# A change to a kernel

A Trainium2 kernel in Tile. Each change is traced through the code before it is run; then its result is given, and at the end why.

## The inputs

From the reference program:

~~~python
D_MODEL = 1024
BATCH = 1
SEQ = 256
DEPTH = 2
N_MIXERS = 2
Q_BLOCK = 128
ROPE_THETA = 10000.0
NORM_EPS = 1e-6
DIFF_HEAD_DIM = 64
DIFF_HEADS = D_MODEL // (2 * DIFF_HEAD_DIM)
DIFF_QK_WIDTH = DIFF_HEADS * 2 * DIFF_HEAD_DIM
DIFF_V_DIM = 2 * DIFF_HEAD_DIM
DIFF_V_WIDTH = DIFF_HEADS * DIFF_V_DIM
MLA_NOPE = 128
MLA_ROPE = 64
MLA_QK_DIM = MLA_NOPE + MLA_ROPE
MLA_V = 128
MLA_HEADS = D_MODEL // MLA_V
MLA_Q_LORA = 3 * D_MODEL // 8
MLA_KV_LORA = D_MODEL // 4
MLA_A_WIDTH = MLA_Q_LORA + MLA_KV_LORA + MLA_ROPE
N_GROUPS = 8
EXPERTS_PER_GROUP = 8
N_EXPERTS = N_GROUPS * EXPERTS_PER_GROUP
TOP_K = 2
EXPERT_FF = D_MODEL // 4
DEPTH_2 = 1
HEAD_DIM = 64
N_HEADS_SWA = D_MODEL // (2 * HEAD_DIM)
N_KV_SWA = max(1, N_HEADS_SWA // 4)
N_HEADS_FOX = D_MODEL // (2 * HEAD_DIM)
WINDOW = 128
BLOCK = 128
D_FF = ((8 * D_MODEL // 3 + 127) // 128) * 128
CONV_WIDTH = 3
EPS = 1e-6
NEG = -1e30
Q_A = N_HEADS_SWA * HEAD_DIM
KV_A = N_KV_SWA * HEAD_DIM
F_B = N_HEADS_FOX
def setup_inputs(seed=0):
    out = dict(first_inputs(seed))
    for name, value in second_inputs(seed + 1).items():
        if name != "x":
            out[name + "_2"] = value
    return out
def setup_inputs(seed=0):
    import zlib
    import numpy as np
    out = dict(_drawn_inputs(seed))
    spreads = {}
    factors = {'diff_lambda_k2': 4.106,
     'mla_q_a_norm': 5.603,
     'mla_kv_a_norm': 2.992,
     'mla_q_norm': 7.694,
     'mla_k_norm': 5.313,
     'moe_b_group': 3.882,
     'moe_b_expert': 3.93,
     'b_ada_2': 3.371,
     'g_attn_2': 7.717,
     'b_f_2': 3.42,
     'sinks_2': 170.309,
     'g_mlp_2': 4.803,
     'conv_b_2': 8.0}
    for name, (base, spread) in spreads.items():
        noise = np.random.default_rng([zlib.crc32(name.encode()), seed]).standard_normal(out[name].shape)
        drawn = base * np.exp(spread * noise) if base else spread * noise
        out[name] = __import__('jax').numpy.asarray(drawn.astype(out[name].dtype))
    for name, factor in factors.items():
        out[name] = (out[name] * factor).astype(out[name].dtype)
    return out
~~~

## The kernel

This version passes the check below. Parts that the changes do not touch are left out, as marked.

~~~python
import math
from contextlib import ExitStack
import concourse.bass as bass
import concourse.tile as tile
from concourse import mybir
from concourse.bass import ds, ts
from concourse._compat import with_exitstack
F32 = mybir.dt.float32
F32R = mybir.dt.float32r
I32 = mybir.dt.int32
AF = mybir.ActivationFunctionType
ALU = mybir.AluOpType
AX = mybir.AxisListType
ET = mybir.EngineType
PSUM = bass.MemoryType.PSUM
P = 128
T = 2
D = 1024
KD = 8
EPS = 1e-6
NEG = -1e30
BIG = 1000.0
CAP = 32
REGIONS = 16
FF2 = 2816
NFF = 22
D_IN = 2312
C_ID, C_MASK, C_ROPE, C_US, C_UI, C_IOTA, C_DIST, C_N = 0, 128, 512, 768, 896, 1024, 1064, 1448
ROWS = (("attn_norm", 16), ("ffn_norm", 16), ("g_attn_2", 8), ("g_mlp_2", 8), ("c_2", 8), ("diff_subln", 1),
        ("mla_q_a_norm", 3), ("mla_kv_a_norm", 2), ("mla_q_nope", 1), ("mla_k_nope", 1))
BCS = (("lq1", 64), ("lk1", 64), ("lq2", 64), ("lk2", 64), ("dq", 64), ("dk", 64), ("mq", 64), ("mk", 64),
       ("rb0", 72), ("rb1", 72), ("bf", 8), ("sinks", 8))
def offsets(table):
    o, n = {}, 0
    for name, k in table:
        o[name] = n
        n += k
    return o, n
VR, NROWS = offsets(ROWS)
BC, NBC = offsets(BCS)
def dram(ap, offset, dims):
    return bass.AP(tensor=ap.tensor, offset=ap.offset + offset, ap=dims)
def view(t, shape):
    v = t[:, :math.prod(shape)]
    if len(shape) == 2:
        v = v.rearrange("p (a b) -> p a b", a=shape[0])
    elif len(shape) == 3:
        v = v.rearrange("p (a b c) -> p a b c", a=shape[0], b=shape[1])
    elif len(shape) == 4:
        v = v.rearrange("p (a b c d) -> p a b c d", a=shape[0], b=shape[1], c=shape[2])
    return v
class Regions:
    def __init__(self, nc, pool, plan):
        self.nc, self.pool, self.plan = nc, pool, plan
        self.pos = {key: i for i, (key, _, _) in enumerate(plan)}
        assert len(self.pos) == len(plan)
        self.free = list(range(REGIONS))
        self.keep = 0
        self.spare, self.turn = [], 0
        self.loaded = self.finished = 0
        self.tiles = {}
    def _tile(self, i, dt):
        return self.pool.tile([P, 2048], dt, tag=f"R{i}", name=f"R{i}")
    def take(self, shape, dt=F32):
        i = self.free.pop(0)
        self.keep = max(0, self.keep - 1)
        return view(self._tile(i, dt), shape), i
    def give(self, *ids):
        self.free.extend(ids)
        self.fill()
    def pieces(self, n):
        if n:
            self.spare = [self.free.pop(0) for _ in range(n)]
            self.keep = max(0, self.keep - n)
        else:
            ids, self.spare = self.spare, []
            self.give(*ids)
    def pair(self):
        n = len(self.spare)
        self.turn = (self.turn + 1) % (n + 2)
        return self._tile(self.spare[self.turn], F32R) if self.turn < n else None
    def want(self, n):
        self.keep = n
        self.fill()
    def fill(self):
        while self.loaded < len(self.plan) and len(self.free) > self.keep:
            key, shape, src = self.plan[self.loaded]
            i = self.free.pop(0)
            v = view(self._tile(i, F32), shape)
            if len(src) == 1:
                self.nc.sync.dma_start(v, src[0])
            else:
                for sub, s in src:
                    self.nc.sync.dma_start(v[sub], s)
            self.tiles[key] = (v, i)
            self.loaded += 1
    def get(self, key):
        return self.tiles[key][0]
    def done(self, *keys):
        for key in keys:
            assert self.pos[key] == self.finished, (key, self.finished)
            self.free.append(self.tiles.pop(key)[1])
            self.finished += 1
        self.fill()
def ada_plan(a, add, parts):
    for s in parts:
        for k in range(8):
            add(("ada", s, k), (2048,), dram(a["w_ada_2"], k * P * 6144 + 2048 * s, [[6144, P], [1, 2048]]))
            yield
    while True:
        yield
# ... lines 112 to 128 left out
    def add(key, shape, *src):
        plan.append((key, shape, src))
    def rows(name, w, ncol, k0, nk, c0, nc_):
        add(name, (nk, nc_), dram(w, k0 * P * ncol + c0, [[ncol, P], [P * ncol, nk], [1, nc_]]))
    for hf in range(2):
# ... lines 134 to 137 left out
    for _ in range(8):
# ... lines 139 to 178 left out
def staged(n, *stages):
    for step in range(n + len(stages) - 1):
        for s in reversed(range(len(stages))):
            if stages[s] is not None and 0 <= step - s < n:
                stages[s](step - s)
@with_exitstack
def tile_model(ctx: ExitStack, tc: tile.TileContext, a: dict, out: bass.AP, stop: int = 6):
    nc = tc.nc
    V, S, G, PE = nc.vector, nc.scalar, nc.gpsimd, nc.tensor
    cp = ctx.enter_context(tc.tile_pool(name="cp", bufs=1))
    sp = ctx.enter_context(tc.tile_pool(name="sp", bufs=1))
    rp = ctx.enter_context(tc.tile_pool(name="rp", bufs=1))
    pp = ctx.enter_context(tc.tile_pool(name="pp", bufs=1, space=PSUM))
    ctx.enter_context(tc.manual_schedule(engines={ET.SP}))
    def sb(shape, tag, bufs=1, dt=F32):
        return sp.tile(shape, dt, tag=tag, name=tag, bufs=bufs)
    def t2(shape):
        return view(sp.tile([P, 512], F32, tag="t2", name="t2", bufs=5), shape)
    def t15():
        return sp.tile([P, 384], F32, tag="t15", name="t15", bufs=8)
    def t1(shape, dt=F32):
        return view(sp.tile([P, 256], dt, tag="t1", name="t1", bufs=9), shape)
    def t4(shape, dt=F32):
        return view(sp.tile([P, 1024], dt, tag="t4", name="t4", bufs=4), shape)
    def phase(*shapes):
        room, o, out = sp.tile([P, 1152], F32, tag="phase", name="phase", bufs=1), 0, []
        for shape in shapes:
            out.append(view(room[:, o:], shape))
            o += math.prod(shape)
        assert o <= 1152
        return out
    def junk(shape):
        return view(sp.tile([P, 384], F32, tag="junk", name="junk", bufs=1), shape)
    def mm_ps():
        return pp.tile([P, 512], F32, tag="mm", name="mm", bufs=3)
    def ad_ps():
        return pp.tile([P, 512], F32, tag="ad", name="ad", bufs=1)
    def token_accs():
        return [[mm_ps(), mm_ps()], [mm_ps(), ad_ps()]]
    def sc_ps():
        return pp.tile([P, 512], F32, tag="sc", name="sc", bufs=2)
    def at_ps():
        return pp.tile([P, 512], F32, tag="at", name="at", bufs=2)
    x = cp.tile([P, T, D], F32, tag="x", name="x")
    for t in range(T):
        nc.sync.dma_start(x[:, t, :], dram(a["x"], t * P * D, [[D, P], [1, D]]))
    con = cp.tile([P, C_N], F32, tag="con", name="con")
# ... lines 226 to 228 left out
    bcs = cp.tile([P, NBC], F32, tag="bcs", name="bcs")
    ffng = cp.tile([P, 2, 8], F32, tag="ffng", name="ffng")
# ... lines 231 to 236 left out
    ident = con[:, C_ID:C_ID + P]
# ... lines 238 to 244 left out
    def bc(name, n):
        return bcs[:, BC[name]:BC[name] + n]
    one = cp.tile([P, 1], F32, tag="one", name="one")
    V.memset(one, 1.0)
    ones = one.to_broadcast([P, P])
    def exp_log():
        S.preload_act_table_set("natural_log_exp_and_others")
# ... lines 252 to 254 left out
    vT = cp.tile([P, NROWS], F32, tag="vT", name="vT")
    V.tensor_copy(vT, pt[:, :NROWS])
    def vcol(nm, n, off=0):
        return vT[:, VR[nm] + off:VR[nm] + off + n]
    def rsqrt(y, u):
        shp = list(y.shape)
        a1 = sp.tile(shp, F32, tag="rs_a", name="rs_a", bufs=4)
        S.activation(a1, u, AF.Ln)
        S.activation(y, a1, AF.Exp, scale=-0.5)
        a2 = sp.tile(shp, F32, tag="rs_b", name="rs_b", bufs=4)
        V.tensor_tensor(a2, y, y, op=ALU.mult)
        V.scalar_tensor_tensor(a2, a2, -0.5, u, op0=ALU.mult, op1=ALU.mult)
        V.scalar_tensor_tensor(y, a2, 1.5, y, op0=ALU.add, op1=ALU.mult)
# ... lines 268 to 273 left out
        V.tensor_tensor_reduce(out=t4((D,)), in0=x[:, 1, :], in1=x[:, 1, :], scale=1.0, scalar=0.0,
                               op0=ALU.mult, op1=ALU.add, accum_out=ss[:, 1:2])
# ... lines 276 to 280 left out
    def split(w):
        shape = tuple(w.shape[1:])
        room = reg.pair()
        if room is None:
            hi, lo = t4(shape, F32R), t4(shape, F32R)
        else:
            hi, lo = view(room[:, 0:1024], shape), view(room[:, 1024:2048], shape)
        S.activation(hi, w, AF.Copy)
        V.tensor_tensor(lo, w, hi.bitcast(F32), op=ALU.subtract)
        return hi, lo
    def split_to(hi, lo, src, scale=None):
        if scale is None:
            S.activation(hi, src, AF.Copy)
            V.tensor_tensor(lo, src, hi.bitcast(F32), op=ALU.subtract)
        else:
            S.activation(hi, src, AF.Copy, scale=scale)
            V.scalar_tensor_tensor(lo, src, scale, hi.bitcast(F32), op0=ALU.mult, op1=ALU.subtract)
    def mm3(acc, lt, rt, start, stop, **kw):
        PE.matmul(acc, lhsT=lt[0], rhs=rt[0], start=start, stop=False, **kw)
        PE.matmul(acc, lhsT=lt[0], rhs=rt[1], start=False, stop=False, **kw)
        PE.matmul(acc, lhsT=lt[1], rhs=rt[0], start=False, stop=stop, **kw)
    cs = cp.tile([P, 8], F32, tag="cs", name="cs")
    ca = vcol("c_2", 8)
    S.activation(cs, ca, AF.Exp, scale=-1.0)
    V.tensor_scalar(cs, cs, 1.0, None, op0=ALU.add)
    V.reciprocal(cs, cs)
    V.tensor_tensor(cs, cs, ca, op=ALU.mult)
    modT = cp.tile([P, 6, 8], F32, tag="modT", name="modT")
    garow = cp.tile([P, 512], F32, tag="garow", name="garow")
    class Ada:
        def __init__(self, *parts):
            self.todo = [(s, k) for s in parts for k in range(8)]
        def step(self, n=1):
            for s, k in self.todo[:n]:
                if k == 0:
                    self.acc = ad_ps()
                w = reg.get(("ada", s, k))
                for j in range(4):
# ... lines 319 to 325 left out
        def finish(self, s):
            adb = t2((512,))
            G.dma_start(adb, dram(a["b_ada_2"], 2048 * s, [[512, 4], [0, 32], [1, 512]]))
            row = t2((512,))
            V.tensor_tensor(row, self.acc, adb, op=ALU.add)
            if s:
                V.tensor_copy(garow[64 * s - 64:64 * s, :], row[64 * s - 64:64 * s, :])
            pt = at_ps()
            for c in range(4):
                PE.transpose(pt[:, ts(c, P)], row[:, ts(c, P)], ident)
            ptv = pt.rearrange("p (c j r) -> p c j r", c=4, j=4)
            for j in range(4):
                vec, k0 = 2 * s + j // 2, 4 * (j % 2)
                if vec not in (2, 5):
                    V.tensor_copy(modT[:, vec, k0:k0 + 4], ptv[:, :, j, 0])
    def gate_half(vec, hf):
        j = (0 if vec == 2 else 2) + hf
        pb = at_ps()
        PE.matmul(pb, lhsT=ident[:, 32 * j:32 * j + 1].to_broadcast([P, P]), rhs=garow, start=True, stop=True)
        g = t2((512,))
        S.activation(g, pb, AF.Copy)
        return g
    def transposed(src, evac):
        for kp in range(4):
            pt = at_ps()
            for k2 in range(2):
                for t in range(T):
                    PE.transpose(pt[:, 256 * k2 + 128 * t:256 * k2 + 128 * t + 128], src(t, 2 * kp + k2), ident)
            for k2 in range(2):
                evac(2 * kp + k2, pt[:, ts(k2, 256)])
    def gained_hT(src, gain, shift=None):
        hi, r0 = reg.take((KD, 256), F32R)
        lo, r1 = reg.take((KD, 256), F32R)
        def ev(k, ps):
            if shift is None:
                split_to(hi[:, k, :], lo[:, k, :], ps, gain[:, k:k + 1])
            else:
                m = t1((256,))
                V.tensor_scalar(m, ps, gain[:, k:k + 1], shift[:, k:k + 1], op0=ALU.mult, op1=ALU.add)
                split_to(hi[:, k, :], lo[:, k, :], m)
        transposed(src, ev)
        return (hi, lo), (r0, r1)
    def gemm_tok(hT, wkeys, ncol, evac, k0=0, beside=None):
# ... lines 369 to 371 left out
        for key, n in wkeys:
            w = reg.get(key)
            step = max(1, 1024 // ncol)
            for b in range(0, n, step):
                m = min(step, n - b)
                ws = split(w[:, b:b + m, :])
                for kk in range(m):
                    for t in range(T):
                        mm3(accs[t][:, :ncol], [z[:, k0 + k, ts(t, P)] for z in hT], [z[:, kk, :] for z in ws],
                            k == 0, k == nk - 1)
                    k += 1
# ... lines 383 to 387 left out
    def out_proj(oT, keys, gate=None):
        accs = token_accs()
        for kp in range(4):
            w = reg.get(keys[kp])
            for kk in range(2):
                k = 2 * kp + kk
                ws = split(w[:, kk, :])
                for t in range(T):
                    for hf in range(2):
                        mm3(accs[t][hf], [z[:, k, ts(t, P)] for z in oT], [z[:, ts(hf, 512)] for z in ws],
                            k == 0, k == 7)
            reg.done(keys[kp])
        add_to_x(accs, gate)
    def add_to_x(accs, gate):
        for hf in range(2):
            if gate is not None:
                g = gate_half(gate, hf)
            for t in range(T):
                xs = x[:, t, ts(hf, 512)]
                if gate is None:
                    V.tensor_tensor(xs, xs, accs[t][hf], op=ALU.add)
                else:
                    tmp = t2((512,))
                    V.tensor_tensor(tmp, accs[t][hf], g, op=ALU.mult)
                    V.tensor_tensor(xs, xs, tmp, op=ALU.add)
    def rope_tables(rt, gq, gk):
        for i, nm in enumerate((gq, gk)):
            g = bc(nm, 64)
            for t in range(T):
                V.tensor_tensor(rt[:, i, t, 0, :], ropec[:, t, 0, :], g, op=ALU.mult)
                V.tensor_tensor(rt[:, i, t, 1, 0:32], ropec[:, t, 1, 0:32], g[:, 32:64], op=ALU.mult)
                V.tensor_tensor(rt[:, i, t, 1, 32:64], ropec[:, t, 1, 32:64], g[:, 0:32], op=ALU.mult)
    def rope(dst, src, rt, i, t, n):
        ta = t2((n, 64))
        tb = t2((n, 64))
        V.tensor_tensor(ta, src, rt[:, i, t, 0:1, :].to_broadcast([P, n, 64]), op=ALU.mult)
        for hf in range(2):
            V.tensor_tensor(tb[:, :, 32 * hf:32 * hf + 32], src[:, :, 32 - 32 * hf:64 - 32 * hf],
                            rt[:, i, t, 1:2, 32 * hf:32 * hf + 32].to_broadcast([P, n, 32]), op=ALU.mult)
        G.tensor_tensor(dst, ta, tb, op=ALU.add)
    def softmax_scores(ps, dst, m0, m1, maxes):
        V.tensor_tensor_reduce(out=dst[:, 0:128], in0=ps[:, 0:128], in1=m0, scale=1.0, scalar=-3.0e38,
                               op0=ALU.add, op1=ALU.max, accum_out=maxes[0])
        V.tensor_tensor_reduce(out=dst[:, 128:384], in0=ps[:, 128:384], in1=m1, scale=1.0, scalar=-3.0e38,
                               op0=ALU.add, op1=ALU.max, accum_out=maxes[1])
    QT = ((0, slice(0, 128)), (1, slice(128, 384)))
    def probsT(pc):
        pt = at_ps()
        for b in range(3):
            PE.transpose(pt[:, ts(b, P)], pc[:, ts(b, P)], ident)
        pT = t15()
        S.activation(pT, pt[:, 0:384], AF.Copy)
        return pT
    def probs(ps, m0, m1, scale, negscale, sink=None):
# ... lines 442 to 449 left out
        elif isinstance(negscale, float):
            V.tensor_scalar(nm_, m, negscale, None, op0=ALU.mult)
        else:
            V.tensor_tensor(nm_, m, negscale, op=ALU.mult)
        for t, sl in QT:
            S.activation(pr[:, sl], pr[:, sl], AF.Exp, bias=nm_[:, t:t + 1],
                         scale=scale if isinstance(scale, float) else scale[:, t:t + 1], accum_out=l[:, t:t + 1])
        if sink is not None:
            es = sb([P, T], "at_es", 4)
# ... lines 459 to 465 left out
    def diff_attention():
# ... lines 467 to 470 left out
        V.tensor_scalar(epsp, u, EPS, None, op0=ALU.mult)
        rt, = phase((2, T, 2, 64))
        rope_tables(rt, "dq", "dk")
        lt = t1((2, 64))
        ls = sb([P, 2], "ls")
        nlam = cp.tile([P, 1], F32, tag="nlam", name="nlam")
        V.tensor_tensor(lt[:, 0, :], bc("lq1", 64), bc("lk1", 64), op=ALU.mult)
        V.tensor_tensor(lt[:, 1, :], bc("lq2", 64), bc("lk2", 64), op=ALU.mult)
        V.tensor_reduce(ls, lt, axis=AX.X, op=ALU.add)
# ... lines 480 to 484 left out
        held = [rv]
        oT = None
        state = {}
        for hf in range(2):
            qkreg, rqk = reg.take((2, T, 512))
            held.append(rqk)
            qk = {}
            for n_, nm in enumerate("qk"):
                dst = qkreg[:, n_].rearrange("p t (g d) -> p t g d", g=8)
                sums = sb([P, T, 8], "sums" + nm, 2)
                def ev(t, ps, n_=n_, dst=dst, sums=sums):
                    pv = ps.rearrange("p (g d) -> p g d", g=8)
                    sq = t2((8, 64))
                    S.activation(sq, pv, AF.Square)
                    V.tensor_reduce(sums[:, t, :], sq, axis=AX.X, op=ALU.add)
                    rope(dst[:, t], pv, rt, n_, t, 8)
                gemm_tok(hT, [(("diff", nm, hf, kh), 4) for kh in range(2)], 512, ev)
                uu = sb([P, T, 8], "uu" + nm, 2)
                V.scalar_tensor_tensor(uu, sums, 1.0 / 64, epsp[:, :, None].to_broadcast([P, T, 8]),
# ... lines 504 to 513 left out
            V.tensor_scalar(nqs, qk["q"][1], -0.125, None, op0=ALU.mult)
            v = vreg[:, hf]
            def evv(t, ps, v=v):
                S.activation(v[:, t, :], ps, AF.Copy, scale=rs[:, t:t + 1])
            gemm_tok(hT, [(("diff", "v", hf, kh), 4) for kh in range(2)], 512, evv)
            if hf == 0:
                o0, ro0 = reg.take((KD, 256), F32R)
                o1, ro1 = reg.take((KD, 256), F32R)
                oT = (o0, o1)
            else:
                reg.give(*hr, held.pop(1))
            def stage_a(hh, qd=qk["q"][0], kd=kd, qs=qs, nqs=nqs):
                qT = t1((256,))
                kT = t1((256,))
                pt = at_ps()
                for t in range(T):
                    PE.transpose(pt[:, ts(t, P)], qd[:, t, 2 * hh:2 * hh + 2, :].rearrange("p a b -> p (a b)"), ident)
                    PE.transpose(pt[:, 256 + 128 * t:384 + 128 * t],
                                 kd[:, t, 2 * hh:2 * hh + 2, :].rearrange("p a b -> p (a b)"), ident)
                S.activation(qT, pt[:, 0:256], AF.Copy)
                V.tensor_copy(kT, pt[:, 256:512])
                m = sb([P, T, 2], "m", 3)
# ... lines 536 to 559 left out
            def stage_b(hh, v=v):
                pc, l2 = state[hh]
                pT = probsT(pc)
                po = at_ps()
                vs = v[:, :, ts(hh, P)]
                PE.matmul(po[:, 0:128], lhsT=pT[:, 0:128], rhs=vs[:, 0, :], start=True, stop=True)
                PE.matmul(po[:, 128:256], lhsT=pT[:, 128:256], rhs=vs[:, 0, :], start=True, stop=False)
                PE.matmul(po[:, 128:256], lhsT=pT[:, 256:384], rhs=vs[:, 1, :], start=False, stop=True)
                so = sb([P, T], "so", 3)
                for t in range(T):
                    S.activation(junk((128,)), po[:, ts(t, P)], AF.Square, accum_out=so[:, t:t + 1])
                o = t1((T, 128))
                V.tensor_copy(o, po[:, 0:256].rearrange("p (t n) -> p t n", t=T))
                uo = sb([P, T], "uo", 3)
                V.scalar_tensor_tensor(uo, so, 1.0 / 128, l2[:, :, 0], op0=ALU.mult, op1=ALU.add)
                ro = sb([P, T], "ro", 3)
                rsqrt(ro, uo)
                state[hh] = (o, ro)
            def stage_c(hh, hf=hf):
                o, ro = state[hh]
                for t in range(T):
                    V.tensor_scalar(o[:, t, :], o[:, t, :], ro[:, t:t + 1], None, op0=ALU.mult)
                pt = at_ps()
                for t in range(T):
                    PE.transpose(pt[:, ts(t, P)], o[:, t, :], ident)
                h = 4 * hf + hh
                split_to(oT[0][:, h, :], oT[1][:, h, :], pt[:, 0:256], sub8)
            staged(4, stage_a, None, stage_b, stage_c)
        Ada(0).step(8)
# ... lines 589 to 592 left out
    def moe(i, held):
        reg.want(1)
        reg.give(*held)
        xT = [t4((4, 256)) for _ in range(2)]
        def ev(k, ps):
            dst = xT[k // 4][:, k % 4, :]
            if k % 2:
                S.activation(dst, ps, AF.Copy)
            else:
                V.tensor_copy(dst, ps)
        transposed(lambda t, k: x[:, t, ts(k, P)], ev)
# ... lines 604 to 608 left out
        for t in range(T):
            for k in range(KD):
                PE.matmul(plv[:, t, :], lhsT=xT[k // 4][:, k % 4, ts(t, P)], rhs=wr[:, k, :],
                          start=(k == 0), stop=(k == KD - 1))
        lg, em, sel, rk, wf = phase((T, 72), (T, 8, 8), (T, 64), (T, 64), (T, 64))
        for t in range(T):
            V.scalar_tensor_tensor(lg[:, t, :], plv[:, t, :], rs[:, t:t + 1], bc(f"rb{i}", 72),
                                   op0=ALU.mult, op1=ALU.add)
        h, rh = reg.take((T, KD, P))
        for t in range(T):
            S.activation(h[:, t].rearrange("p k q -> p q k"), x[:, t, :].rearrange("p (q k) -> p q k", k=8),
                         AF.Copy, scale=rs[:, t:t + 1])
        gl = lg[:, :, 0:8]
        el = lg[:, :, 8:72]
        io8b = iota[:, 32:40][:, None, :].to_broadcast([P, T, 8])
        gain = ffng[:, i, :]
        def b8(z):
            return z.to_broadcast([P, T, 8])
        def first_max(src, tag):
            mx = sb([P, T, 1], tag + "mx")
            V.tensor_reduce(mx, src, axis=AX.X, op=ALU.max)
            eq = sb([P, T, 8], tag + "eq")
            V.tensor_tensor(eq, src, b8(mx), op=ALU.is_equal)
            V.scalar_tensor_tensor(eq, eq, -100.0, io8b, op0=ALU.mult, op1=ALU.add)
            mi = sb([P, T, 1], tag + "mi")
            V.tensor_reduce(mi, eq, axis=AX.X, op=ALU.min)
            oh = sb([P, T, 8], tag + "oh")
            V.tensor_tensor(oh, eq, b8(mi), op=ALU.is_equal)
            return mx, oh
# ... lines 638 to 645 left out
        V.scalar_tensor_tensor(e2, o1, NEG, e1, op0=ALU.mult, op1=ALU.add)
        m2, o2 = first_max(e2, "b")
        o12 = sb([P, T, 8], "o12")
        V.tensor_tensor(o12, o1, o2, op=ALU.add)
        for t in range(T):
            V.tensor_tensor(sel[:, t].rearrange("p (g e) -> p g e", g=8), goh[:, t, :, None].to_broadcast([P, 8, 8]),
                            o12[:, t, None, :].to_broadcast([P, 8, 8]), op=ALU.mult)
        pk = at_ps()
        PE.matmul(pk[:, 0:128], lhsT=ustrict, rhs=sel.rearrange("p t e -> p (t e)"), start=True, stop=False,
                  skip_group_check=True)
        PE.matmul(pk[:, 64:128], lhsT=ones, rhs=sel[:, 0, :], start=False, stop=True, skip_group_check=True)
        pc = at_ps()
        PE.matmul(pc[:, 0:64], lhsT=ones, rhs=sel[:, 0, :], start=True, stop=False)
        PE.matmul(pc[:, 0:64], lhsT=ones, rhs=sel[:, 1, :], start=False, stop=True)
        V.scalar_tensor_tensor(rk, sel, -BIG, pk[:, 0:128].rearrange("p (t e) -> p t e", t=2),
                               op0=ALU.mult, op1=ALU.add)
        def combine():
            ge = sb([P, T, 8], "ge")
            V.tensor_tensor(ge, gl, b8(gmx), op=ALU.subtract)
            S.activation(ge, ge, AF.Exp)
            gs = sb([P, T, 1], "gs")
            V.tensor_reduce(gs, ge, axis=AX.X, op=ALU.add)
            ed = sb([P, T, 1], "ed")
            V.tensor_tensor(ed, m2, m1, op=ALU.subtract)
            S.activation(ed, ed, AF.Exp)
            w1 = sb([P, T, 1], "w1")
            V.scalar_tensor_tensor(w1, ed, 1.0, gs, op0=ALU.add, op1=ALU.mult)
            V.reciprocal(w1, w1)
            w2 = sb([P, T, 1], "w2")
            V.tensor_tensor(w2, ed, w1, op=ALU.mult)
            ow = sb([P, T, 8], "ow")
            V.tensor_tensor(ow, o1, b8(w1), op=ALU.mult)
            ow2 = sb([P, T, 8], "ow2")
            V.tensor_tensor(ow2, o2, b8(w2), op=ALU.mult)
            V.tensor_tensor(ow, ow, ow2, op=ALU.add)
            for t in range(T):
                V.tensor_tensor(wf[:, t].rearrange("p (g e) -> p g e", g=8),
                                goh[:, t, :, None].to_broadcast([P, 8, 8]),
                                ow[:, t, None, :].to_broadcast([P, 8, 8]), op=ALU.mult)
            cmx = sb([1, 16], "cmx")
            V.tensor_reduce(cmx, pc[0:1, 0:64].rearrange("p (g e) -> p g e", g=16), axis=AX.X, op=ALU.max)
            cnt = sb([1, 16], "cnt", 1, I32)
            V.tensor_copy(cnt, cmx)
            return cnt
        sl4 = iota[:, 0:32][:, None, :].to_broadcast([P, 4, 32])
        reg.done(("wr", i))
        ovx = [t2((4, P)) for _ in range(2)]
        ovy = [t2((512,)) for _ in range(2)]
        ov4 = [t15() for _ in range(4)]
        r2 = sb([P, T, 4], "r2")
        def one_hot(rks, ov=False):
            gm = view(ov4[0], (T, 4, 32)) if ov else t1((T, 4, 32))
            for t in range(T):
                V.tensor_tensor(gm[:, t], sl4, rks[:, t, :, None].to_broadcast([P, 4, 32]), op=ALU.is_equal)
            return gm
        def gather_half(gm, xg, hb):
            pg = sc_ps()
            for k4 in range(4):
                for t in range(T):
                    PE.matmul(pg[:, ts(k4, P)], lhsT=h[:, t, 4 * hb + k4, :], rhs=gm[:, t].rearrange("p a b -> p (a b)"),
                              start=(t == 0), stop=(t == 1))
            V.tensor_tensor(xg[hb], pg.rearrange("p (k n) -> p k n", k=4),
                            gain[:, 4 * hb:4 * hb + 4, None].to_broadcast([P, 4, P]), op=ALU.mult)
        def slots():
            xg = t4((KD, P))
            return [xg[:, 0:4, :], xg[:, 4:8, :]]
        def gather(rks, ov=False):
            gm = one_hot(rks, ov)
            xg = ovx if ov else slots()
            for hb in range(2):
                gather_half(gm, xg, hb)
            return gm, xg
        def scatter_matrix(g, gm, ov=False):
            gw = view(ov4[1], (T, 4, 32)) if ov else t1((T, 4, 32))
            for t in range(T):
                V.tensor_tensor(gw[:, t], gm[:, t], wf[:, t, 4 * g:4 * g + 4, None].to_broadcast([P, 4, 32]),
                                op=ALU.mult)
            ptr = at_ps()
            for t in range(T):
                PE.transpose(ptr[:, ts(t, P)], gw[:, t].rearrange("p a b -> p (a b)"), ident)
            sc = ov4[2][:, 0:256] if ov else t1((256,))
            S.activation(sc, ptr[:, 0:256], AF.Copy)
            return sc
        def gate_up_chunk(g, pgu, xg, c):
            for nm, co in (("g", 0), ("u", 256)):
                w = reg.get(("moe", i, g, nm, c))
                for kk in range(2):
                    for j in range(4):
                        gate_up_mm(pgu, xg, 2 * c + kk, j, co, w[:, j, ts(kk, 256)])
        def gate_up(g, xg, ov=False):
            pgu = ad_ps()
            for c in range(4):
                gate_up_chunk(g, pgu, xg, c)
            return hidden(pgu, ov)
        def gate_up_mm(pgu, xg, k, j, co, w):
            PE.matmul(pgu[32 * j:32 * j + 32, co:co + 256], lhsT=xg[k // 4][:, k % 4, 32 * j:32 * j + 32], rhs=w,
                      start=(k == 0 and co == 0), stop=(k == 7), skip_group_check=True)
        def hidden(pgu, ov):
            hid = ov4[3][:, 0:256] if ov else t1((256,))
            S.activation(hid, pgu[:, 0:256], AF.Silu)
            hd = ov4[0][:, 0:256] if ov else t1((256,))
            V.tensor_tensor(hd, hid, pgu[:, 256:512], op=ALU.mult)
            pt = at_ps()
            for k in range(2):
                PE.transpose(pt[:, ts(k, P)], hd.rearrange("p (q k) -> p k q", k=2)[:, k, :], ident)
            hT2 = view(ov4[1], (2, P)) if ov else t1((2, P))
            V.tensor_copy(hT2, pt[:, 0:256].rearrange("p (k n) -> p k n", k=2))
            return hT2
        def down(g, hT2, sc, ov=False):
            y = None if ov else t4((D,))
            for hf in range(2):
                py = mm_ps()
                for k in range(2):
                    w = reg.get(("moe", i, g, "d", 2 * hf + k))
                    for j in range(4):
                        PE.matmul(py[32 * j:32 * j + 32, :], lhsT=hT2[:, k, 32 * j:32 * j + 32], rhs=w[:, j, :],
                                  start=(k == 0), stop=(k == 1))
                yh = ovy[hf] if ov else y[:, ts(hf, 512)]
                S.activation(yh, py, AF.Copy)
                for t in range(T):
                    po = mm_ps()
                    PE.matmul(po, lhsT=sc[:, ts(t, P)], rhs=yh, start=True, stop=True)
                    xs = x[:, t, ts(hf, 512)]
                    V.tensor_tensor(xs, xs, po, op=ALU.add)
        def more_rounds(g):
            V.tensor_scalar(r2, r2, float(CAP), None, op0=ALU.subtract)
            gm, xg = gather(r2, True)
            sc = scatter_matrix(g, gm, True)
            pgu = ad_ps()
            for c in range(4):
                for w, co in ((a["moe_w_gate"], 0), (a["moe_w_up"], 256)):
                    for jh in range(2):
                        for j in range(2):
                            G.dma_start(ovy[j], dram(w, (i * 64 + 4 * g + 2 * jh + j) * 1024 * 256 + c * 512,
                                                     [[2048, P], [1, 512]]))
                        for kk in range(2):
                            for j in range(2):
                                gate_up_mm(pgu, xg, 2 * c + kk, 2 * jh + j, co, ovy[j][:, ts(kk, 256)])
            down(g, hidden(pgu, True), sc, True)
        def rounds(g, first):
            with tc.If(n > first * CAP):
                with tc.For_i(0, (n - first * CAP + CAP - 1) // CAP, 1):
                    more_rounds(g)
        gm, xg = one_hot(rk[:, :, 0:4]), slots()
        pgu = ad_ps()
        for c in range(4):
            if c % 2 == 0:
                gather_half(gm, xg, c // 2)
            gate_up_chunk(0, pgu, xg, c)
            reg.done(*[("moe", i, 0, nm, c) for nm in "gu"])
        cnt = combine()
        for g in range(16):
            n = nc.values_load(cnt[0:1, g:g + 1], min_val=0, max_val=256)
            hT2 = gate_up(g, xg) if g else hidden(pgu, False)
            sc = scatter_matrix(g, gm)
            if g:
                with tc.If(n > CAP):
                    V.tensor_scalar(r2, rk[:, :, 4 * g:4 * g + 4], float(CAP), None, op0=ALU.subtract)
                    gm_o, xg_o = gather(r2, True)
                    sc_o = scatter_matrix(g, gm_o, True)
                    hT2_o = gate_up(g, xg_o, True)
                reg.done(*[("moe", i, g, nm, c) for c in range(4) for nm in "gu"])
            if g < 15:
                gm, xg = gather(rk[:, :, 4 * g + 4:4 * g + 8])
            if g == 14:
                reg.want(8)
            down(g, hT2, sc)
            if g:
                with tc.If(n > CAP):
                    down(g, hT2_o, sc_o, True)
                    rounds(g, 2)
            else:
                with tc.If(n > CAP):
                    V.tensor_copy(r2, rk[:, :, 0:4])
                    rounds(g, 1)
            if g == 15:
                reg.want((11, 9)[i])
            reg.done(*[("moe", i, g, "d", c) for c in range(4)])
        reg.give(rh)
    def mla():
        reg.pieces(2)
        hT, hr = gained_hT(lambda t, k: x[:, t, ts(k, P)], vcol("attn_norm", 8, 8))
        u, rs = row_norm(True)
        epsp = sb([P, T], "epsp")
        V.tensor_scalar(epsp, u, EPS, None, op0=ALU.mult)
        rt, kpe, pq = phase((2, T, 2, 64), (T, 64), (512,))
        rope_tables(rt, "mq", "mk")
        aa, raa = reg.take((T, 704))
        sa = sb([P, T, 3], "sa")
        def ev0(t, ps):
            S.activation(junk((384,)), ps[:, 0:384], AF.Square, accum_out=sa[:, t, 0:1])
            V.tensor_copy(aa[:, t, 0:448], ps)
        def ev1(t, ps):
            S.activation(aa[:, t, 448:704], ps, AF.Copy)
            V.tensor_tensor_reduce(out=t1((256,)), in0=aa[:, t, 384:640], in1=aa[:, t, 384:640], scale=1.0,
                                   scalar=0.0, op0=ALU.mult, op1=ALU.add, accum_out=sa[:, t, 1:2])
        gemm_tok(hT, [(("mla_a", 0, kh), 4) for kh in range(2)], 448, ev0)
        gemm_tok(hT, [(("mla_a", 1, 0), 8)], 256, ev1)
        reg.want(8)
        reg.give(*hr)
        ua = sb([P, T, 2], "ua")
        for c, n in ((0, 384), (1, 256)):
            V.scalar_tensor_tensor(ua[:, :, c:c + 1], sa[:, :, c:c + 1], 1.0 / n, epsp[:, :, None],
                                   op0=ALU.mult, op1=ALU.add)
        ra = sb([P, T, 2], "ra")
        rsqrt(ra, ua)
        aT0, ra0 = reg.take((KD, 256), F32R)
        aT1, ra1 = reg.take((KD, 256), F32R)
        aT = (aT0, aT1)
        for t in range(T):
            S.activation(aa[:, t, 384:640], aa[:, t, 384:640], AF.Copy, scale=ra[:, t, 1:2])
            V.tensor_scalar(aa[:, t, 0:384], aa[:, t, 0:384], ra[:, t, 0:1], None, op0=ALU.mult)
            S.activation(aa[:, t, 640:704], aa[:, t, 640:704], AF.Copy, scale=rs[:, t:t + 1])
        ga = vcol("mla_q_a_norm", 5)
        for k in (3, 4, 0, 1, 2):
            pt = at_ps()
            for t in range(T):
                PE.transpose(pt[:, ts(t, P)], aa[:, t, ts(k, P)], ident)
            split_to(aT0[:, k, :], aT1[:, k, :], pt[:, 0:256], ga[:, k:k + 1])
        for t in range(T):
            S.activation(junk((64,)), aa[:, t, 640:704], AF.Square, accum_out=sa[:, t, 2:3])
# ... lines 867 to 870 left out
        held = []
        oT = None
        state = {}
        for i in range(2):
# ... lines 875 to 884 left out
            for c in range(2):
                ws = split(w[:, :, ts(c, 512)])
                for t in range(T):
                    ps = mm_ps()
                    for k in range(2):
                        mm3(ps, [z[:, 3 + k, ts(t, P)] for z in aT], [z[:, k, :] for z in ws], k == 0, k == 1)
                    hh = 2 * c
                    pv = ps.rearrange("p (h s d) -> p h s d", h=2, s=2)
                    for j in range(2):
                        S.activation(junk((128,)), pv[:, j, 0, :], AF.Square, accum_out=ks[:, t, hh + j:hh + j + 1])
                    V.tensor_copy(kn[:, t, hh:hh + 2, :], pv[:, :, 0, :])
                    S.activation(vv[:, t, hh:hh + 2, :], pv[:, :, 1, :], AF.Copy)
            reg.done(("kvb", i))
            uk = sb([P, T, 4], "uk", 2)
# ... lines 899 to 907 left out
            for j2 in range(2):
                w = reg.get(("qb", 2 * i + j2))
                accs = [mm_ps() for _ in range(T)]
                for b, m in ((0, 2), (2, 1)):
                    ws = split(w[:, b:b + m, :])
                    for kk in range(m):
                        for t in range(T):
                            mm3(accs[t][:, 0:384], [z[:, b + kk, ts(t, P)] for z in aT], [z[:, kk, :] for z in ws],
                                b + kk == 0, b + kk == 2)
                for t in range(T):
                    pv = accs[t][:, 0:384].rearrange("p (h d) -> p h d", h=2)
                    for j in range(2):
                        S.activation(junk((192,)), pv[:, j, :], AF.Square,
                                     accum_out=qss[:, t, 2 * j2 + j:2 * j2 + j + 1])
                    S.activation(qn[:, t, 2 * j2:2 * j2 + 2, :], pv[:, :, 0:128], AF.Copy)
                    rope(qp[:, t, 2 * j2:2 * j2 + 2, :], pv[:, :, 128:192], rt, 0, t, 2)
                reg.done(("qb", 2 * i + j2))
# ... lines 925 to 932 left out
            if i == 0:
                o0, ro0 = reg.take((KD, 256), F32R)
                o1, ro1 = reg.take((KD, 256), F32R)
                oT = (o0, o1)
            else:
                reg.give(ra0, ra1, raa)
            def stage_a(h, qp=qp, kp=kp, qn=qn, kn=kn, qs=qs, nqs=nqs):
                if h % 2 == 0:
                    pt = at_ps()
                    for t in range(T):
                        PE.transpose(pt[:, ts(t, P)], qp[:, t, h:h + 2, :].rearrange("p a b -> p (a b)"), ident)
                        PE.transpose(pt[:, 256 + 128 * t:384 + 128 * t],
                                     kp[:, t, h:h + 2, :].rearrange("p a b -> p (a b)"), ident)
                    V.tensor_copy(pq, pt)
                pt = at_ps()
                for t in range(T):
                    PE.transpose(pt[:, ts(t, P)], qn[:, t, h, :], ident)
                    PE.transpose(pt[:, 256 + 128 * t:384 + 128 * t], kn[:, t, h, :], ident)
                qT = t1((256,))
                kT = t1((256,))
                S.activation(qT, pt[:, 0:256], AF.Copy)
                V.tensor_scalar(kT, pt[:, 256:512], gqk[:, 0:1], None, op0=ALU.mult)
                ps = sc_ps()
# ... lines 956 to 961 left out
            def stage_b(h, vv=vv, i=i):
                pT = probsT(state[h])
                po = at_ps()
                PE.matmul(po[:, 0:256], lhsT=vv[:, 0, h, :], rhs=pT[:, 0:256], start=True, stop=False,
                          skip_group_check=True)
                PE.matmul(po[:, 128:256], lhsT=vv[:, 1, h, :], rhs=pT[:, 256:384], start=False, stop=True,
                          skip_group_check=True)
                split_to(oT[0][:, 4 * i + h, :], oT[1][:, 4 * i + h, :], po[:, 0:256])
            staged(4, stage_a, None, stage_b)
        reg.give(*held)
# ... lines 972 to 974 left out
    def modulated_hT(gname, sc_i, sh_i, tables=False):
        gm_ = sb([P, 8], "gmod", 2)
        V.scalar_tensor_tensor(gm_, modT[:, sc_i, :], 1.0, vcol(gname, 8), op0=ALU.add, op1=ALU.mult)
        _, rs = row_norm(tables)
        xn, rx = reg.take((T, D))
        S.activation(xn[:, 0, :], x[:, 0, :], AF.Copy, scale=rs[:, 0:1])
        V.tensor_scalar(xn[:, 1, :], x[:, 1, :], rs[:, 1:2], None, op0=ALU.mult)
        hT, hr = gained_hT(lambda t, k: xn[:, t, ts(k, P)], gm_, modT[:, sh_i, :])
        reg.give(rx)
        return hT, hr
    def mixer():
# ... lines 986 to 993 left out
        def evkv(t, ps):
            for r in range(2):
                V.tensor_copy(kd[:, t, :, :].rearrange("p (v r) d -> p v r d", r=2)[:, :, r, :],
                              ps[:, 0:128].rearrange("p (v d) -> p v d", v=2))
            S.activation(va[:, t].rearrange("p a b -> p (a b)"), ps[:, 128:256], AF.Copy)
            V.tensor_tensor(fl[:, t, :], ps[:, 256:264], bc("bf", 8), op=ALU.add)
        gemm_tok(hT, [(("mix", "kv", kh), 4) for kh in range(2)], 264, evkv)
        def ev_to(dst):
            def f(t, ps):
                (S.activation(dst[:, t, :], ps, AF.Copy) if t else V.tensor_copy(dst[:, t, :], ps))
            return f
        ada = Ada(1, 2)
# ... lines 1006 to 1008 left out
        S.activation(ab, ab, AF.Exp, scale=-1.0)
        V.tensor_scalar(ab, ab, 1.0, None, op0=ALU.add)
        S.activation(ab, ab, AF.Ln)
        V.scalar_tensor_tensor(fl, fl, 0.0, ab, op0=ALU.min, op1=ALU.subtract)
# ... lines 1013 to 1019 left out
        for t in range(T):
            PE.transpose(pf2[0:8, ts(t, P)], fc[:, t, :], ident)
        V.tensor_scalar(nfT, pf2[0:8, 0:256], -8.0, None, op0=ALU.mult)
        o0, ro0 = reg.take((KD, 256), F32R)
# ... lines 1024 to 1026 left out
        def pair_T(src):
            pt = at_ps()
            for t in range(T):
                PE.transpose(pt[:, ts(t, P)], src(t), ident)
            dst = t1((256,))
            V.tensor_copy(dst, pt[:, 0:256])
            return dst
        def av(po, c, v0, v1, pT):
            rs_ = slice(64 * c, 64 * c + 64)
            PE.matmul(po[rs_, 0:256], lhsT=v0, rhs=pT[:, 0:256], start=True, stop=False, skip_group_check=True)
            PE.matmul(po[rs_, 128:256], lhsT=v1, rhs=pT[:, 256:384], start=False, stop=True, skip_group_check=True)
        def swa_a(h):
            hp, c = divmod(h, 2)
# ... lines 1040 to 1053 left out
        def swa_b(h):
            hp, c = divmod(h, 2)
            if c == 0:
                state["po"] = at_ps()
            pT = probsT(state[h])
            av(state["po"], c, va[:, 0, hp // 2, :], va[:, 1, hp // 2, :], pT)
            if c == 1:
                split_to(oT[0][:, hp, :], oT[1][:, hp, :], state["po"][:, 0:256])
        def fox_a(h):
            hp, c = divmod(h, 2)
# ... lines 1064 to 1067 left out
            rsl = slice(64 * c, 64 * c + 64)
            eh = ident[0:8, h:h + 1].to_broadcast([8, P])
            ps = sc_ps()
            PE.matmul(ps[:, 0:128], lhsT=qT[rsl, 0:128], rhs=kT[rsl, 0:128], start=True, stop=False)
# ... lines 1072 to 1075 left out
        def fox_b(h):
            hp, c = divmod(h, 2)
            if c == 0:
                state["po"] = at_ps()
            pT = probsT(state[h])
            av(state["po"], c, vb[:, 0, ts(h, 64)], vb[:, 1, ts(h, 64)], pT)
            if c == 1:
                split_to(oT[0][:, 4 + hp, :], oT[1][:, 4 + hp, :], state["po"][:, 0:256])
        staged(8, swa_a, None, swa_b)
        for nm, dst in (("qb", qb), ("kb", kb), ("vb", vb)):
# ... lines 1086 to 1092 left out
    def mlp(held):
        cw = t1((2, P))[0:88]
        G.dma_start(cw, a["p_conv"])
        pt = at_ps()
        for j in range(2):
            PE.transpose(pt[:, 88 * j:88 * j + 88], cw[:, j, :], ident[0:88, 0:88])
        cT = view(t15(), (4, 44))
        V.tensor_copy(cT, pt[:, 0:176].rearrange("p (a b) -> p a b", a=4))
# ... lines 1101 to 1103 left out
        gf, rgf = reg.take((D,))
        G.dma_start(gf, dram(a["g_final_2"], 0, [[0, P], [1, D]]))
        accs = token_accs()
        state = {}
        def up(j):
            i, j2 = divmod(j, 2)
            ps = sc_ps()
            us = t2((2, 256))
            for b in range(2):
                ws = split(reg.get(("up", b, i))[:, :, ts(j2, P)])
                for k in range(KD):
                    mm3(ps[:, ts(b, 256)], [z[:, k, :] for z in ws], [z[:, k, :] for z in hT], k == 0, k == KD - 1)
            for b in range(2):
                c = 22 * b + j
# ... lines 1118 to 1124 left out
            V.tensor_tensor(us[:, 0, :], us[:, 0, :], us[:, 1, :], op=ALU.mult)
            hs = (t1((256,), F32R), t1((256,), F32R))
            split_to(hs[0], hs[1], us[:, 0, :])
            state[j] = hs
        def down(j):
            i, j2 = divmod(j, 2)
            hs = state.pop(j)
            ws = split(reg.get(("down", i))[:, j2, :])
            for t in range(T):
                for hf in range(2):
                    mm3(accs[t][hf], [z[:, ts(t, P)] for z in hs], [z[:, ts(hf, 512)] for z in ws],
                        j == 0, j == NFF - 1)
            if j2 == 1:
                reg.done(("up", 0, i), ("up", 1, i), ("down", i))
# ... lines 1139 to 1141 left out
        for t in range(T):
            xo = t4((D,))
            V.scalar_tensor_tensor(xo, x[:, t, :], rs[:, t:t + 1], gf, op0=ALU.mult, op1=ALU.mult)
            nc.sync.dma_start(dram(out, t * P * D, [[D, P], [1, D]]), xo)
    held = diff_attention()
    if stop >= 2:
        moe(0, held)
    if stop >= 3:
        held = mla()
# ... lines 1151 to 1153 left out
        held = mixer()
    if stop >= 6:
        mlp(held)
    else:
        for t in range(T):
            nc.sync.dma_start(dram(out, t * P * D, [[D, P], [1, D]]), x[:, t, :])
_WEIGHTS = ['x', 'diff_w_in', 'diff_w_out', 'mla_w_a', 'mla_w_qb', 'mla_w_kvb', 'mla_w_out', 'moe_w_group',
            'moe_w_expert', 'moe_w_gate', 'moe_w_up', 'moe_w_down', 'w_ada_2', 'b_ada_2', 'w_in_2', 'w_out_2',
# ... lines 1162 to 1203 left out
def kernel(**inputs):
    import numpy as _np
    import concourse.bacc as _bacc
    import concourse.tile as _tile
    from concourse import mybir as _mybir
    from concourse.bass_utils import run_bass_kernel_spmd as _run
    nc = _bacc.Bacc("TRN2", target_bir_lowering=False, num_devices=1)
    arrays, args = {}, {}
    for name, a in _arrays(inputs).items():
        arrays[f"in_{name}_dram"] = a
        args[name] = nc.dram_tensor(f"in_{name}_dram", a.shape, _mybir.dt.from_np(a.dtype),
                                    kind="ExternalInput").ap()
    out = nc.dram_tensor("out_0_dram", (1, 256, 1024), _mybir.dt.float32, kind="ExternalOutput").ap()
# ... lines 1217 to 1221 left out
~~~

## The check

Each version is built for the chip and then run in the instruction-level simulator with its race detector on. The run must end, and the outputs must be finite and agree with the reference within bounds. A version can fail by a data race, a semaphore race, a deadlock, NaN or inf, wrong values, a read of memory that it has not written, or a refusal by the build. The simulator fills memory that was never written with NaN and refuses most reads of bytes that still belong to an earlier tile. Tile gives a tile its slot at its first write; tiles of one tag take their slots in the order in which the code first writes them, while other ready work may be reordered; a deadlock over slots is found when the kernel is built.

## Change 1, to the kernel above

~~~diff
--- before.py
+++ after.py
@@ -690,7 +690,10 @@
         sl4 = iota[:, 0:32][:, None, :].to_broadcast([P, 4, 32])
         reg.done(("wr", i))
         ovx = [t2((4, P)) for _ in range(2)]
-        ovy = [t2((512,)) for _ in range(2)]
+        ovy = [sp.tile([P, 512], F32R, tag="t2", name="t2", bufs=5) for _ in range(2)]
+        ovw = t2((512,))
+        ovs = sb([P, 256], "ovs", 1, F32R)
+        ovw1 = sb([P, 1], "ovw1")
         ov4 = [t15() for _ in range(4)]
         r2 = sb([P, T, 4], "r2")
         def one_hot(rks, ov=False):
@@ -722,10 +725,15 @@
                                 op=ALU.mult)
             ptr = at_ps()
             for t in range(T):
-                PE.transpose(ptr[:, ts(t, P)], gw[:, t].rearrange("p a b -> p (a b)"), ident)
-            sc = ov4[2][:, 0:256] if ov else t1((256,))
+                PE.transpose(ptr[:, ts(t, P)], gm[:, t].rearrange("p a b -> p (a b)"), ident)
+            for t in range(T):
+                PE.matmul(ptr[:, 256:257], lhsT=gw[:, t].rearrange("p a b -> p (a b)"), rhs=one,
+                          start=(t == 0), stop=(t == 1))
+            sc = ovs if ov else t1((256,), F32R)
             S.activation(sc, ptr[:, 0:256], AF.Copy)
-            return sc
+            ws = ovw1 if ov else sb([P, 1], "ws", 2)
+            V.tensor_copy(ws, ptr[:, 256:257])
+            return sc, ws
         def gate_up_chunk(g, pgu, xg, c):
             for nm, co in (("g", 0), ("u", 256)):
                 w = reg.get(("moe", i, g, nm, c))
@@ -752,7 +760,7 @@
             V.tensor_copy(hT2, pt[:, 0:256].rearrange("p (k n) -> p k n", k=2))
             return hT2
         def down(g, hT2, sc, ov=False):
-            y = None if ov else t4((D,))
+            sc, ws = sc
             for hf in range(2):
                 py = mm_ps()
                 for k in range(2):
@@ -760,11 +768,16 @@
                     for j in range(4):
                         PE.matmul(py[32 * j:32 * j + 32, :], lhsT=hT2[:, k, 32 * j:32 * j + 32], rhs=w[:, j, :],
                                   start=(k == 0), stop=(k == 1))
-                yh = ovy[hf] if ov else y[:, ts(hf, 512)]
-                S.activation(yh, py, AF.Copy)
+                if ov:
+                    yh, yl = ovy
+                else:
+                    y = t4((2, 512), F32R)
+                    yh, yl = y[:, 0, :], y[:, 1, :]
+                split_to(yh, yl, py, ws)
                 for t in range(T):
                     po = mm_ps()
-                    PE.matmul(po, lhsT=sc[:, ts(t, P)], rhs=yh, start=True, stop=True)
+                    PE.matmul(po, lhsT=sc[:, ts(t, P)], rhs=yh, start=True, stop=False)
+                    PE.matmul(po, lhsT=sc[:, ts(t, P)], rhs=yl, start=False, stop=True)
                     xs = x[:, t, ts(hf, 512)]
                     V.tensor_tensor(xs, xs, po, op=ALU.add)
         def more_rounds(g):
@@ -774,13 +787,10 @@
             pgu = ad_ps()
             for c in range(4):
                 for w, co in ((a["moe_w_gate"], 0), (a["moe_w_up"], 256)):
-                    for jh in range(2):
-                        for j in range(2):
-                            G.dma_start(ovy[j], dram(w, (i * 64 + 4 * g + 2 * jh + j) * 1024 * 256 + c * 512,
-                                                     [[2048, P], [1, 512]]))
+                    for j in range(4):
+                        G.dma_start(ovw, dram(w, (i * 64 + 4 * g + j) * 1024 * 256 + c * 512, [[2048, P], [1, 512]]))
                         for kk in range(2):
-                            for j in range(2):
-                                gate_up_mm(pgu, xg, 2 * c + kk, 2 * jh + j, co, ovy[j][:, ts(kk, 256)])
+                            gate_up_mm(pgu, xg, 2 * c + kk, j, co, ovw[:, ts(kk, 256)])
             down(g, hidden(pgu, True), sc, True)
         def rounds(g, first):
             with tc.If(n > first * CAP):
@@ -796,8 +806,14 @@
         cnt = combine()
         for g in range(16):
             n = nc.values_load(cnt[0:1, g:g + 1], min_val=0, max_val=256)
-            hT2 = gate_up(g, xg) if g else hidden(pgu, False)
+            if g:
+                pgu = ad_ps()
+                for c in range(4):
+                    gate_up_chunk(g, pgu, xg, c)
             sc = scatter_matrix(g, gm)
+            if g < 15:
+                gm, xg = gather(rk[:, :, 4 * g + 4:4 * g + 8])
+            hT2 = hidden(pgu, False)
             if g:
                 with tc.If(n > CAP):
                     V.tensor_scalar(r2, rk[:, :, 4 * g:4 * g + 4], float(CAP), None, op0=ALU.subtract)
@@ -805,8 +821,6 @@
                     sc_o = scatter_matrix(g, gm_o, True)
                     hT2_o = gate_up(g, xg_o, True)
                 reg.done(*[("moe", i, g, nm, c) for c in range(4) for nm in "gu"])
-            if g < 15:
-                gm, xg = gather(rk[:, :, 4 * g + 4:4 * g + 8])
             if g == 14:
                 reg.want(8)
             down(g, hT2, sc)
~~~

### Trace

1. Hunks, in the diff's order.
 - a: `ovy` becomes two F32R tiles on tag `t2`. New are `ovw` (`t2`), `ovs` ([P,256] F32R), `ovw1` ([P,1]).
 - b: `scatter_matrix` transposes `gm` instead of `gw`, adds a two-matmul group into `ptr[:, 256:257]`, and returns `(sc, ws)`; tags `t1` and `ws`.
 - c: `down` unpacks the pair, allocates `y` per half on `t4`, splits `py` into `yh`/`yl` scaled by `ws`, and scatters with two F32R matmuls.
 - d: `more_rounds` streams each weight through `ovw`.
 - e: the expert loop runs gate/up, then `scatter_matrix`, next `gather`, `hidden`; the old `gather` after `reg.done` goes.

2. Tag `t2`, five slots. Long-lived now are `ovx` (2), `ovy` (2) and `ovw` (1), which makes exactly 5. Does anything else on `t2` take its first write while they live? The printed lines of `moe` create no other `t2`: `gather` uses `ovx`/`t4`, `hidden` uses `ov4`/`t1`, and the normal half of `down` uses `t4`. `finish` and `rope` are outside `moe`; `Ada(0)` comes before it, and the `t2` tiles of `mla` come after the last use at g=15. The lines left out in `moe` (604–608, 638–645) are not visible. On the printed lines five tiles fit five slots.

3. Do the one-hot and the weight vector reproduce the old product? Old: out[token] = Σ_slot gm·wf·y[slot]. New: Σ_slot gm[token,slot]·(ws[slot]·y[slot]), with ws[slot] = Σ_token gw[token,slot]. These agree only if each slot holds at most one token. `rk` is `sel * -BIG + pk`, so a selected token holds rank − 1000 and an unselected one holds a count ≥ 0. The iota row is unseen, but `gather_half` already sums `h` over every token that matches a slot, so the passing gather needs one token per slot. With one token, ws is its weight; an empty slot has ws = 0 and a zero column. For `r2`, rank 0 becomes −1032 and matches nothing in the second round, as required. The algebra holds.

4. PSUM bits in `ptr`. Two transposes fill columns 0:128 and 128:256. Then the matmul t=0 with `start=True` clears the bank's bits, but per the Trainium skill's PSUM page not its data. The matmul t=1 adds to column 256, whose bit t=0 set. Could a transpose land between the two matmuls and clear that bit? Transposes need only `gm`, while matmul t needs `gw[:, t]`, which is computed from `gm`; the transposes are written first, ready no later, and share one tile on one engine. Nothing accumulates in 0:256. S reads 0:256 and V reads 256:257 of one bank; both accesses are through the tile `ptr`, so Tile serializes the two engines.

5. New operands. `one` is [P,1] F32 set by `V.memset(one, 1.0)`; with `lhsT` `gw` [128,128] F32 the output is [128,1], contracting 128 tokens. `ws` is a [P,1] F32 scale in SBUF. In `split_to`, S writes `hi = py*ws`; V then takes `py` (its only PSUM input), scalar `ws` and `hi.bitcast(F32)`. Is `.bitcast` available on the bare tiles `ovy`? Bare tiles already take AP methods such as `pt.rearrange` and `one.to_broadcast`; a builder distinction for bitcast is not shown. `sc`, `yh`, `yl` are all F32R, written by S or V as F32R, the form that `mm3` feeds. `sc` holds 0 and 1, exact in F32R, and hi+lo keeps the value.

6. `down`, both halves. hf=0: `py` gets its two matmuls per quadrant, then the split, then `po` for t=0,1 with hi `start=True`, lo `start=False, stop=True`, then the adds into `x`. Tag `mm` has 3 slots: `py`, `po`, `po`; the next `py` waits on the split of the first, which depends on nothing later. In the overflow form hf=1 rewrites `ovy`, after the hf=0 matmuls that read them; Tile tracks that write-after-read. No cycle forms.

7. Tag `t4`, four slots. The order of first writes is xg(g+1), y(g,0), y(g,1), xg(g+2), y(g+1,0)... At g=1, xg(2) is written after gate/up of expert 1 reads xg(1). Live at most are xg(g+1) and two y tiles, plus a departing xg. The fifth needs one of the four slots free, and the readers of the oldest precede it in program order. It fits at g=0 and at g=15, where no gather occurs.

8. Tag `t1`, nine slots. Per expert: gw(g), sc(g), gm(g+1), hid, hd, hT2, with gm(g) from before: seven. gm(g) ends at the transposes, sc(g) and hT2 end in `down(g)`, and gm(g+1) ends in the next `scatter_matrix`. Two spare slots remain, and each wait is on earlier code.

9. Reordering. Does `gm, xg = gather(...)` overwrite something needed later? `scatter_matrix(g, gm)` took the old `gm` first; the overflow block uses `gm_o, xg_o`; `down` uses only `hT2` and `sc`. At g=0 `pgu` is the one built before `combine`. Tag `ad` has one bank: `hidden` reads `pgu` before the If opens another `ad_ps`. The calls to `reg.done` keep their order, and `gather` takes no region, so the SP order of weight loads is unchanged.

10. Overflow buffers. `hidden` with ov writes `hd` into `ov4[0]` (gm) and `hT2` into `ov4[1]` (gw). `scatter_matrix` has read both, including the new transposes of `gm`, earlier in program order. `ovs` and `ovw1` are written in the first If and read in the second, under the same `n > CAP`; at g=0 `more_rounds` writes them itself. `ov4[2]` is now never written and never read, so it claims no slot.

11. `more_rounds` with `ovw`. At c=0, gate, j=0..3: kk=0 gives k=0, so `start` is true once per 32-partition quadrant; the up half at column 256 finds its bits clear and overwrites. At c=3, kk=1, k=7 stops. The DMA offset covers expert 4g+j, as 2·jh+j did. Each DMA waits on the matmuls that read `ovw` before.

12. Space. Growth is `ovs` 1024 bytes plus three padded small tiles, about 1.1 KiB. Formed from printed tags: regions 131072, large `sp` tags 54272, printed `cp` tiles about 19.3 KB, near 204.7 KB of about 212,800 bytes. The small `sb` tags and hidden tiles cannot be totalled, so a residual risk stays.

13. Weighing: no fault was followed to a failure. The riskiest new access is the group in `ptr[:, 256:257]` beside the transposes, closed by the line order in `scatter_matrix` and by nothing accumulating in 0:256. Next are the full `t2` tag and the unseen space total. The forecast is a pass.

Verdict before the run: it passes the check (chance of passing: 81 in 100).

### Result

The version passed the check.

## Why change 1 passed

A near version deadlocked:

~~~text
DeadlockException: Deadlock detected!
Tile sc_o_2470 (needed by I-2407, BassTileConditionalBlock from kernel.py::794) is waiting for a slot of tag 'sc_o' (without tag= or offset=, a tile's tag is its name) of pool 'sp' (bufs=1); all of that tag's slots are held by sc_o_2237.
If the tiles on a line above must be live at the same time, raise bufs= for their tag or give some of them another tag.
  line 1229, in kernel: with _tile.TileContext(nc) as tc:
~~~

From that version to this one:

~~~diff
--- before.py
+++ after.py
@@ -693,4 +693,6 @@
         ovy = [sp.tile([P, 512], F32R, tag="t2", name="t2", bufs=5) for _ in range(2)]
         ovw = t2((512,))
+        ovs = sb([P, 256], "ovs", 1, F32R)
+        ovw1 = sb([P, 1], "ovw1")
         ov4 = [t15() for _ in range(4)]
         r2 = sb([P, T, 4], "r2")
@@ -728,7 +730,7 @@
                 PE.matmul(ptr[:, 256:257], lhsT=gw[:, t].rearrange("p a b -> p (a b)"), rhs=one,
                           start=(t == 0), stop=(t == 1))
-            sc = sb([P, 256], "sc_o", 1, F32R) if ov else t1((256,), F32R)
+            sc = ovs if ov else t1((256,), F32R)
             S.activation(sc, ptr[:, 0:256], AF.Copy)
-            ws = sb([P, 1], "ws_o" if ov else "ws", 1 if ov else 2)
+            ws = ovw1 if ov else sb([P, 1], "ws", 2)
             V.tensor_copy(ws, ptr[:, 256:257])
             return sc, ws
~~~

The place that could most easily break is the overflow scatter matrix. For g ≥ 1 the first `with tc.If(n > CAP)` writes it through `sc_o = scatter_matrix(g, gm_o, True)`. The second If reads it in `down(g, hT2_o, sc_o, True)`. The same second If then runs `rounds(g, 2)`, where `more_rounds` calls `scatter_matrix(g, gm, True)` and writes a scatter matrix again.

The near version made a fresh tile on each call, `sb([P, 256], "sc_o", 1, F32R)`. Its message says that `sc_o_2470`, needed by a `BassTileConditionalBlock`, waits for a slot of tag `sc_o` (bufs=1) held by `sc_o_2237`. By the hunk headers, line 794 of the near version is `with tc.If(n > first * CAP):` in `rounds`, so the waiting block is that If, which `rounds` opens inside the If that calls it. Likely the holder is the tile of the same expert's first If. Tile schedules an If as one discrete unit and releases a tile only after all its accessors. The nested block then likely needs a slot that is freed only when the second If around it completes.

In this version `ovs = sb([P, 256], "ovs", 1, F32R)` and `ovw1` are created once per `moe` call, before the expert loop, and `sc = ovs if ov else t1((256,), F32R)` rewrites them in place. A rewrite needs ordering after the earlier reads, not a second slot. The kernel before the change did the same with `ov4[2][:, 0:256]`.

The slot rule comes from the message; the unit and release rules are Tile's.

The trace in hindsight. The forecast was right. Step 10 came closest: it put `ovs` and `ovw1` in the first If and their reads in the second. It did not say that `more_rounds` rewrites them inside that second If for g ≥ 1, nor that a fresh tile there would need a second slot. Step 13 ranked the group in `ptr[:, 256:257]` as riskiest instead.

The recounts agree: five `t2` tiles, seven of nine `t1`, 54272 bytes for the large tags.

The pass settles for the build the space doubt of step 12, the `bitcast` doubt of step 5 and the fit of `t2` in step 2, which rested on left-out lines. Step 3 rested on the unseen iota values, and the agreement with the reference supports it. Chip behaviour: not run.

To carry over. When a helper called in two sibling If blocks allocates its result on a tag with bufs=1, check whether a later block both reads the earlier tile and calls the helper again; a buffer allocated once before the loop and rewritten in place needs no second slot.
